# A change to a kernel

A Trainium2 kernel in raw Bass. Each change is traced through the code before it is run; then its result is given, and at the end why.

## The inputs

From the reference program:

~~~python
D_MODEL = 1024
BATCH = 1
SEQ = 512
DEPTH = 1
CHUNK = 64
N_MEM = 256
EPS = 1e-6
ROPE_THETA = 10000.0
NEG = -1e30
A_HEADS = 4
A_DK = 64
A_DV = 2 * A_DK
A_QK_W = A_HEADS * 2 * A_DK
A_WIDTH = A_HEADS * A_DV
Q_BLOCK = 128
B_HEADS = 8
B_DH = 64
B_WIDTH = B_HEADS * B_DH
B_LEFT_CHUNKS = 8
B_MAX_REL = 256
X_HEADS = 4
X_DH = D_MODEL // X_HEADS
D_FF = -(-(8 * D_MODEL) // (3 * 256)) * 256
OFF_QA = 0
OFF_KA = OFF_QA + A_QK_W
OFF_VA = OFF_KA + A_QK_W
OFF_QB = OFF_VA + A_WIDTH
OFF_KB = OFF_QB + B_WIDTH
OFF_VB = OFF_KB + B_WIDTH
OFF_GA = OFF_VB + B_WIDTH
OFF_GB = OFF_GA + D_MODEL
IN_COLS = OFF_GB + D_MODEL
DEPTH_2 = 2
QBLOCK = 64
N_EVEN = (DEPTH_2 + 1) // 2
N_ODD = DEPTH_2 // 2
A_HEADS_2 = 8
A_HEAD_DIM = 64
A_WIDTH_2 = A_HEADS_2 * A_HEAD_DIM
IDX_HEADS = 16
IDX_DIM = 64
TOPK_MAX = 256
REL_BUCKETS = 32
REL_MAX_DIST = 128
B_GROUPS = 8
B_GROUP_DIM = 64
B_WIDTH_2 = B_GROUPS * B_GROUP_DIM
B_CHUNK = 128
C_HEADS = 8
C_KEY_DIM = 128
C_VAL_DIM = 128
D_FF_2 = 2816
def setup_inputs(seed=0):
    out = dict(first_inputs(seed))
    for name, value in second_inputs(seed + 1).items():
        if name != "x":
            out[name + "_2"] = value
    return out
def setup_inputs(seed=0):
    import zlib
    import numpy as np
    out = dict(_drawn_inputs(seed))
    spreads = {}
    factors = {'rel_bias': 5.01,
     'norm_cross_g': 4.871,
     'norm_mem_g': 3.845,
     'ab_idx_k_norm_2': 196.992,
     'ab_b_s_2': 57.557,
     'ffn_conv_b_2': 21.002,
     'norm_ffn_g': 4.368,
     'rel_bias_2': 11.158,
     'hgrn_lb_2': 6.696,
     'ab_gmlp_norm_2': 24.859,
     'c_out_norm_2': 17.11,
     'ffn_norm_2': 8.0}
    for name, (base, spread) in spreads.items():
        noise = np.random.default_rng([zlib.crc32(name.encode()), seed]).standard_normal(out[name].shape)
        drawn = base * np.exp(spread * noise) if base else spread * noise
        out[name] = __import__('jax').numpy.asarray(drawn.astype(out[name].dtype))
    for name, factor in factors.items():
        out[name] = (out[name] * factor).astype(out[name].dtype)
    return out
~~~

## The kernel

This version passes the check below. Parts that the changes do not touch are left out, as marked.

~~~python
import numpy as np
import concourse.bass as bass
from concourse import mybir
from contextlib import ExitStack
P = 128
S = 512
NT = S // P
D = 1024
KD = D // P
NM = 256
FF = 2816
KF = FF // P
CH = 64
RING = 4
AHEAD = RING - 1
# ... lines 16 to 25 left out
STAGES = [
# ... lines 27 to 30 left out
    ("hf", 8, 8), ("hq", 8, 8), ("hi", 8, 8), ("hg", 8, 8), ("hout", 8, 8),
    ("c1_up", 44, 44), ("c1_dn", 22, 8),
]
U0, T0 = {}, {}
_u = _t = 0
for _name, _nu, _nt in STAGES:
    U0[_name], T0[_name] = _u, _t
    _u += _nu
    _t += _nt
NU = _u
# ... lines 41 to 54 stand in the diff
COL["ik"] = 81
COL["cn"] = 82
COL["lb"] = 83
COL["conv"] = 99
NCOLS = 99 + 2 * 44 * 4
def build(nc, wstream, xT_d, memT_d, cols_d, const_d, mask_d, lam_d, bandA_d, bandB_d, ws_d, bs_d, gg_d, out_d):
    f32, f32r, bf16, u8 = mybir.dt.float32, mybir.dt.float32r, mybir.dt.bfloat16, mybir.dt.uint8
    ALU, ACT, AX = mybir.AluOpType, mybir.ActivationFunctionType, mybir.AxisListType
    mult, add, sub = ALU.mult, ALU.add, ALU.subtract
    ctx = ExitStack()
    sems = {}
    def sem(name):
        if name not in sems:
            sems[name] = ctx.enter_context(nc.semaphore(name))
        return sems[name]
    with ctx:
        def sb(name, shape, dt=f32, to=ctx):
            return to.enter_context(nc.sbuf_tensor(name, shape, dt))
        x = sb("x", [P, KD, S])
        h_hi, h_lo = sb("h_hi", [P, KD, S], f32r), sb("h_lo", [P, KD, S], f32r)
        w_raw = sb("w_raw", [P, RING, D])
        w_hi, w_lo = sb("w_hi", [P, RING, D], f32r), sb("w_lo", [P, RING, D], f32r)
        scr = sb("scr", [P, 6, S])
        sumsq, rstd, rtok = sb("sumsq", [P, S]), sb("rstd", [P, S]), sb("rtok", [P, NT])
        gfm = sb("gfm", [P, KD])
        cols = sb("cols", [P, NCOLS])
        ident, perm, ones = sb("ident", [P, P]), sb("perm", [P, P]), sb("ones", [P, P])
# ... lines 82 to 91 left out
        qka = sb("qka", [P, 8, S], to=m1a)
        with ExitStack() as rope:
            cosT, sinT, lamv = sb("cosT", [P, S], to=rope), sb("sinT", [P, S], to=rope), sb("lamv", [P, 4, 64], to=rope)
# ... lines 95 to 103 left out
        with ExitStack() as cr:
            ck, cv = sb("ck", [P, KD, NM], to=cr), sb("cv", [P, 2, D], to=cr)
# ... lines 106 to 112 left out
        with ExitStack() as ab:
# ... lines 114 to 122 left out
            with ExitStack() as abs_:
# ... lines 124 to 128 left out
                ikd, ikT, iw = sb("ikd", [P, NT, 2, CH], to=abs_), sb("ikT", [P, S], to=abs_), sb("iw", [P, NT, P], to=abs_)
        with ExitStack() as hg:
            io = sb("io", [P, NT, D], to=hg)
# ... lines 132 to 141 left out
        bank = [ctx.enter_context(nc.psum_tensor(f"bank{i}", [P, S], f32)) for i in range(8)]
        unit_done = sem("unit_done")
        hi_done = sem("hi_done")
        lo_done = sem("lo_done")
        loaded = [sem(f"loaded{i}") for i in range(RING)]
        bank_free = sem("bank_free")
# ... lines 148 to 150 left out
        LEN = {a: b for a, b, _ in STAGES}
        TILES = {a: c for a, _, c in STAGES}
        class Link:
            def __init__(self, s):
                self.s, self.n, self.i, self.per = s, 0, None, 0
            def __call__(self, eng, ins):
                ins.then_inc(self.s, 1)
                self.n += 1
                eng.wait_ge(self.s, self.n if self.i is None else self.i * self.per + self.n)
# ... lines 160 to 171 left out
        HB = (4, 5, 2)
        def nb(name):
            return NORMS.index(name)
        X_FROM = {"cross": "wout", "ffn": "wco", "final": "ffn_dn", "ffn0": "about", "mix1": "c0_dn",
                  "ffn1": "hout", "final2": "c1_dn"}
        def fb(name):
            return 8 * SPLIT_NORMS.index(name)
        SC0, n = {}, 0
        for name, count in (("merge", 8), ("ffn_up", KF), ("c0_up", 2 * KF), ("hf", 8), ("hq", 8),
                            ("c1_up", 2 * KF)):
            SC0[name] = n
# ... lines 183 to 190 stand in the diff
            else:
# ... lines 192 to 201 stand in the diff
                    sp.wait_ge(lo_done, i * RING + (s - RING + 1))
                    nc.sync.dma_start(w_raw[:, s, :], wstream[bass.ds(i * RING + s, 1), :, :].rearrange("a p n -> p (a n)"))\
                        .then_inc(loaded[s], 16)
            for u in range(turns * RING, NU):
                sp.wait_ge(lo_done, u - RING + 1)
                nc.sync.dma_start(w_raw[:, u % RING, :], wstream[u, :, :]).then_inc(loaded[u % RING], 16)
            for k in range(KD):
                sp.wait_ge(sem("y_ready"), k + 1)
                nc.sync.dma_start(out_d[:, k], x[:, k]).then_inc(sem("out_done"), 16)
            sp.wait_ge(sem("out_done"), 16 * KD)
        @block.gpsimd
        def _(pool):
            def low(u):
                s = u % RING
                pool.wait_ge(hi_done, u + 1)
                nc.gpsimd.tensor_tensor(w_lo[:, s, :], w_raw[:, s, :], w_hi[:, s, :].bitcast(f32), sub).then_inc(lo_done, 1)
            def low_turns(a, b):
                with pool.Fori(a // RING, b // RING) as i:
                    for s in range(RING):
                        pool.wait_ge(hi_done, i * RING + (s + 1))
                        nc.gpsimd.tensor_tensor(w_lo[:, s, :], w_raw[:, s, :], w_hi[:, s, :].bitcast(f32), sub).then_inc(lo_done, 1)
# ... lines 223 to 250 left out
        def _(act):
            A = nc.scalar.activation
            def feed(u):
                if u >= NU:
                    return
                s = u % RING
                act.wait_ge(loaded[s], 16 * (u // RING + 1))
                if u >= RING:
                    act.wait_ge(unit_done, u - RING + 1)
                A(w_hi[:, s, :], w_raw[:, s, :], ACT.Copy).then_inc(hi_done, 1)
            def feed_turn(i, u):
                s = u % RING
                act.wait_ge(loaded[s], i * 16 + 16 * (u // RING + 1))
                act.wait_ge(unit_done, i * RING + (u - RING + 1))
                A(w_hi[:, s, :], w_raw[:, s, :], ACT.Copy).then_inc(hi_done, 1)
            def feed_stage(name):
                for j in range(LEN[name]):
                    feed(U0[name] + j + AHEAD)
            def feed_rest(name, done=0):
                for j in range(done, LEN[name]):
                    feed(U0[name] + j + AHEAD)
            def feed_ahead(stage, k, done=0):
                if stage is None:
                    return
                if stage not in HALVED:
                    js = [k] if k >= done else []
                else:
                    half = LEN[stage] // 2 + 1
# ... lines 279 to 309 stand in the diff
                A(rstd[:], bank[4][:], ACT.Sqrt, bias=eps[:], scale=1.0 / D).then_inc(sem("rms_done"), 1)
# ... lines 311 to 326 stand in the diff
                act.wait_ge(unit_done, U0["qka"] + j + 1)
                if j >= 2:
                    act.wait_ge(sem("rot_done"), j - 1)
                A(scr[:, j % 2, :], bank[(T0["qka"] + j) % 4][:], ACT.Copy).then_inc(sem("qraw"), 1)
            feed_stage("va")
            feed_stage("vb")
            for j in range(QB0):
                feed(U0["qkb"] + j + AHEAD)
# ... lines 335 to 358 left out
            A(st[:, 20:36], st[:, 4:20], ACT.Sqrt, bias=eps[:], scale=1.0 / ADV).then_inc(sem("oa_rms"), 1)
            for hd in range(AH):
                act.wait_ge(sem("ya_t"), hd + 1)
                A(ya_hi[:, hd], bank[4 + hd % 2][:], ACT.Identity, scale=st[:, 36:37]).then_inc(sem("ya_h"), 1)
# ... lines 363 to 391 left out
            for g in range(4):
                u = MU[g]
                for j in range(4):
                    if g < 2:
                        act.wait_ge(bank_free, T0["gates"] + 4 * g + j + 1)
                        src = (va, gates1)[g][:, j]
                    else:
                        feed(u + j + AHEAD)
                        act.wait_ge(scaled, SC0["merge"] + 4 * (g - 2) + j + 1)
                        src = bank[(MT[g] + j) % 4][:]
# ... lines 402 to 433 left out
                    A(scr[:, j, :], bank[(T0["ffn_up"] + 2 * j) % 4][:], ACT.Silu).then_inc(sem("fu_s"), 1)
# ... lines 435 to 450 left out
            act.wait_ge(sem("ik_t"), 1)
            A(ikT[:], bank[5][:], ACT.Identity, scale=cols[:, COL["ik"]:COL["ik"] + 1]).then_inc(sem("ik_done"), 1)
            for n in range(3 * IH):
# ... lines 454 to 457 left out
                A(scr[:, n % 2, 0:w], bank[4 + n % 4][:, 0:w], ACT.Relu, scale=1.0 / 32).then_inc(sem("is_r"), 1)
# ... lines 459 to 464 left out
            def gelus(n):
                if n % 3 == 2 and n < 24:
                    feed(U0["uv"] + n // 3 + AHEAD)
                if n == 27:
                    for j in range(8):
                        act.wait_ge(bank_free, T0["uv"] + j + 1)
# ... lines 471 to 474 left out
            for t in range(NT):
                act.wait_ge(sem("vg_c"), t + 1)
                A(scr[:, t, :], vgn[:, t], ACT.Square, accum_out=st[:, 48 + t:49 + t]).then_inc(sem("vg_ss"), 1)
            act.wait_ge(sem("vg_ss"), NT)
            A(st[:, 52:56], st[:, 48:52], ACT.Sqrt, bias=eps[:], scale=1.0 / S).then_inc(sem("vg_rms"), 1)
# ... lines 480 to 484 left out
            def conv_up(tag, layer):
                u0, c0 = U0[tag + "_up"], COL["conv"] + layer * 8 * KF
                def turn(i, fed=0):
                    for j in range(2):
                        for half in range(2):
# ... lines 490 to 495 left out
                            A(scr[:, b, :], bank[(T0[tag + "_up"] + b) % 4][:], ACT.Identity,
                              scale=col(ch + 2), bias=col(ch + 3)).then_inc(sem(tag + "_y"), 1)
                        act.wait_ge(bank_free, i * 4 + (T0[tag + "_up"] + 2 * j + 1))
# ... lines 499 to 506 left out
            norm("mix1", "c0_dn", fed=range(U0["hf"] + AHEAD, U0["hf"] + AHEAD + 2))
# ... lines 508 to 510 left out
            for j in range(8):
                if j >= 2:
                    feed(U0["hf"] + j + AHEAD)
                act.wait_ge(scaled, SC0["hf"] + j + 1)
                A(hb[:, j], bank[(T0["hf"] + j) % 4][:], ACT.Sigmoid).then_inc(sem("h_sig"), 1)
            for j in range(8):
# ... lines 517 to 526 stand in the diff
                    A(sumsq[:, 0:P], io[:, t, hd * P:(hd + 1) * P], ACT.Square, accum_out=hss[:, t, hd:hd + 1]).then_inc(sem("h_sq"), 1)
                    act.wait_ge(sem("h_sq"), NT * hd + t + 1)
            for hd in range(CHD):
# ... lines 530 to 551 left out
            A(hrs[:], hss[:], ACT.Sqrt, bias=eps[:], scale=1.0 / P).then_inc(sem("h_rms"), 1)
            feed(U0["hg"] + 7 + AHEAD)
            for j in range(8):
                act.wait_ge(bank_free, T0["hg"] + j + 1)
# ... lines 556 to 565 left out
        def _(dve):
            V = nc.vector
            link = Link(sem("dchain"))
            def settle():
                link(dve, dve.drain())
            def norm(name, stage=None, src=x, ntok=S, hi=h_hi, lo=h_lo, to=rstd):
                n, c0 = 8 * nb(name), COL[name]
                if n:
                    dve.wait_ge(sem("ss_done"), nb(name))
                def low(k):
                    if hi is None:
                        return
# ... lines 578 to 596 stand in the diff
                dve.wait_ge(sem("sq_done"), sq)
                if k == 1:
                    V.tensor_tensor(to, slots[:, 0], slots[:, 1], add).then_inc(sem("acc_done"), 2)
                else:
                    dve.wait_ge(sem("acc_done"), done)
                    V.tensor_tensor(to, to, slots[:, k % 2], add).then_inc(sem("acc_done"), 1)
            def adds(name, k):
                if name in HALVED:
                    return {0: range(4), 4: (4,), 5: (5,), 6: (6,), 7: (7,)}.get(k, ())
                return (k,) if k < KD else ()
            def add_tile(name, k):
                dve.wait_ge(unit_done, U0[name] + ((k // 4 + 1) * LEN[name] // 2 if name in HALVED else k + 1))
                V.tensor_tensor(x[:, k], x[:, k], bank[(T0[name] + k) % 4][:], add).then_inc(bank_free, 1)
# ... lines 610 to 625 stand in the diff
                link(dve, V.tensor_tensor(scr[:, 3, :], scr[:, 4, :], scr[:, 4, :], mult))
# ... lines 627 to 635 stand in the diff
            def release(count=1):
                dve.drain().then_inc(bank_free, count)
            def copies(name, dst, scale=None, after=None, rs=rstd, count=None):
                for j in range(count or TILES[name]):
                    dve.wait_ge(unit_done, U0[name] + (j + 1 if LEN[name] == TILES[name] else LEN[name]))
                    w = dst(j).shape[-1]
                    V.scalar_tensor_tensor(dst(j), bank[(T0[name] + j) % 4][:, 0:w], scale(j) if scale else 1.0, rs[:, 0:w], mult, mult)\
                        .then_inc(bank_free, 1)
                    if after:
                        after(j)
            def token_copies(name, dst, token_tile=lambda j: j):
                dve.wait_ge(unit_done, U0[name] + LEN[name])
                for j in range(TILES[name]):
                    t = token_tile(j)
                    V.tensor_scalar(dst(j), bank[(T0[name] + j) % 4][:], rtok[:, t:t + 1], None, mult).then_inc(bank_free, 1)
            V.memset(eps[:], EPS).then_inc(sem("const_done"), 1)
            V.memset(ones[:], 1.0).then_inc(sem("const_done"), 1)
# ... lines 653 to 670 stand in the diff
                p = j % 2
                dve.wait_ge(sem("qraw"), j + 1)
                V.tensor_tensor(qka[:, j], bank[(T0["qka"] + j) % 4][:], cosT[:], mult).then_inc(bank_free, 1)
                dve.wait_ge(sem("rot_done"), j + 1)
                if j >= 2:
                    dve.wait_ge(sem("rope_done"), j - 1)
                V.tensor_tensor(scr[:, 2 + p, :], bank[5 + p][:], sinT[:], mult).then_inc(sem("rope_s"), 1)
# ... lines 678 to 683 stand in the diff
            dve.wait_ge(sem("lam_exp"), 1)
            link(dve, V.tensor_scalar(st[:, 60:61], st[:, 3:4], st[:, 2:3], LAM_INIT, sub, sub))
            def max_a(n):
# ... lines 687 to 701 left out
            for n in range(AH * NT):
# ... lines 703 to 707 left out
                V.tensor_scalar(scr[:, 2 * p, 0:w], scr[:, 2 * p, 0:w], rec[:, p, 0:1], None, mult).then_inc(sem("dchain"), 1)
# ... lines 709 to 714 left out
                if n % 3 == 0 and n:
                    j = QB0 + n // 3 - 1
                    dve.wait_ge(unit_done, U0["qkb"] + j + 1)
                    V.scalar_tensor_tensor((qb if j < 4 else kb)[:, j % 4], bank[3][:], 0.125 if j < 4 else 1.0, rstd[:], mult, mult)\
                        .then_inc(bank_free, 1)
            out_a(AH * NT - 1)
            dve.drain().then_inc(sem("oa_ss"), 1)
# ... lines 722 to 743 left out
            def raw_tile(name, j, dst):
                dve.wait_ge(unit_done, U0[name] + j + 1)
                V.tensor_tensor(dst, bank[6 + j % 2][:], rstd[:], mult).then_inc(bank_free, 1)
            def biased(tag, band, slot=lambda hd: hd):
                def vmax(n):
# ... lines 749 to 751 left out
                    link(dve, V.tensor_tensor_reduce(out=scr[:, p, 0:w], in0=bank[4 + p][:, 0:w], in1=band[:, slot(n // NT), S - w:S],
                                                     scale=1.0, scalar=-3e38, op0=add, op1=ALU.max, accum_out=mx[:, p, 0:1]))
                    V.tensor_scalar(nm[:, p, 0:1], mx[:, p, 0:1], -1.0, None, mult).then_inc(sem(tag + "_max"), 1)
                return vmax
            def pair_low(tag, hi, lo):
                def evac(n):
                    if n % 8 == 7:
                        g = n // 8
                        dve.wait_ge(sem(tag + "_h"), g + 1)
                        V.tensor_tensor(lo[:, g], bank[2 + g % 2][:], hi[:, g].bitcast(f32), sub).then_inc(sem(tag + "_l"), 1)
# ... lines 762 to 770 left out
            for g in range(4):
# ... lines 772 to 779 left out
                dve.wait_ge(unit_done, u + 1)
                if g:
                    dve.wait_ge(sem("mg_l"), 2 * g)
                for j in range(2):
                    V.tensor_tensor(scr[:, 4 + j, :], scr[:, 2 * j, :], bank[(t + j) % 4][:], mult).then_inc(bank_free, 1)
                dve.wait_ge(unit_done, u + 2)
                for j in range(2):
                    V.tensor_tensor(scr[:, 2 * j + 1, :], scr[:, 2 * j + 1, :], bank[(t + 2 + j) % 4][:], mult).then_inc(bank_free, 1)
                for j in range(2):
                    dve.wait_ge(bank_free, t + 3 + j)
                    V.tensor_tensor(scr[:, 4 + j, :], scr[:, 4 + j, :], scr[:, 2 * j + 1, :], add).then_inc(sem("mg_f"), 1)
                for j in range(2):
                    dve.wait_ge(sem("mg_h"), 2 * g + j + 1)
# ... lines 793 to 798 stand in the diff
            copies("cq", lambda j: cq[:, j], count=4)
            def cx_max(n):
                p = n % 2
                dve.wait_ge(sem("cx_s"), n + 1)
                link(dve, V.reduce_max(mx[:, p, 0:1], bank[4 + p][:, 0:NM], AX.X, negate=True))
# ... lines 804 to 815 left out
            dve.wait_ge(h_ready, fb("ffn") + 8)
            u0, t0 = U0["ffn_up"], T0["ffn_up"]
            with dve.Fori(0, KF // 2) as i:
                link.begin(i, 2)
                for j in range(2):
                    scale_tile(bank[(t0 + 2 * j) % 4][:], i * 4 + (u0 + 2 * j + 1))
                    dve.wait_ge(unit_done, i * 4 + (u0 + 2 * j + 2))
                    link(dve, V.tensor_tensor(scr[:, 2 + j, :], bank[(t0 + 2 * j + 1) % 4][:], rstd[:], mult))
                    dve.wait_ge(sem("fu_s"), i * 2 + (j + 1))
                    V.tensor_tensor(scr[:, 2 + j, :], scr[:, j, :], scr[:, 2 + j, :], mult).then_inc(bank_free, 2)
# ... lines 826 to 831 left out
            dve.wait_ge(unit_done, U0["ix"] + 1)
            V.tensor_tensor(ikT[:], bank[T0["ix"] % 4][:], rstd[:], mult).then_inc(bank_free, 1)
            dve.wait_ge(sem("ix_t"), 1)
            link(dve, V.tensor_copy(iw[:].rearrange("p t c -> p (t c)"), bank[5][:]))
            for t in range(NT):
                link(dve, V.tensor_tensor_reduce(out=sumsq[:, 0:CH], in0=iw[:, t, 0:CH], in1=iw[:, t, 0:CH], scale=1.0, scalar=0.0,
                                                 op0=mult, op1=add, accum_out=st[:, 40 + t:41 + t]))
            dve.drain().then_inc(sem("ik_ss"), 1)
            dve.wait_ge(sem("ik_rms"), 1)
            link(dve, V.reciprocal(st[:, 44:48], st[:, 44:48]))
# ... lines 842 to 847 stand in the diff
            settle()
            link(dve, V.memset(onesrow, 1.0))
            def topk_round(m):
# ... lines 851 to 919 left out
            def conv_up(tag, layer):
                u0, t0, c0 = U0[tag + "_up"], T0[tag + "_up"], COL["conv"] + layer * 8 * KF
                dve.drain().then_inc(sem(tag + "_f"), 2)
                with dve.Fori(0, KF // 2) as i:
                    link.begin(i, 4)
                    for j in range(2):
                        for half in range(2):
# ... lines 927 to 933 left out
                            V.scalar_tensor_tensor(scr[:, b, 2:S], pt[:, 0:S - 2], cols[:, bass.ds(ch, 1)],
                                                   scr[:, b, 2:S], mult, add).then_inc(bank_free, 1)
                        dve.wait_ge(bank_free, i * 4 + (t0 + 2 * j + 2))
# ... lines 937 to 953 left out
            dve.drain().then_inc(sem("lb_d"), 1)
# ... lines 955 to 968 left out
            for j in range(8):
                scale_tile(bank[(T0["hf"] + j) % 4][:], U0["hf"] + j + 1)
# ... lines 971 to 973 left out
                link(dve, V.tensor_scalar(hk[:, j], hb[:, j], -1.0, 1.0, mult, add))
                V.tensor_scalar(hb[:, j], hb[:, j], 2.0 ** -63, None, ALU.max).then_inc(sem("h_g"), 1)
            for j in range(8):
# ... lines 977 to 987 stand in the diff
            def exponents(n):
                hd, lv = n // LV, n % LV
# ... lines 990 to 997 left out
            def scores_in(i):
# ... lines 999 to 1002 left out
                out, src = at[:, hd % 2], bank[HB[i % 3]][:].rearrange("p (t q) -> p t q", t=NT)
                mask = mkl[:, lv:lv + 1, :].to_broadcast([P, NT, P])
                if lv:
                    by_half = lambda a: a.rearrange("p t (c s m) -> p t c s m", s=2, m=P >> lv)[:, :, :, 1]
                    out, src, mask = by_half(out), by_half(src), by_half(mask)
                V.copy_predicated(out, mask, src).then_inc(sem("h_cp"), 1)
            def head_out(hd):
                dve.wait_ge(sem("h_o"), hd + 1)
                V.tensor_copy(io[:, :, hd * P:(hd + 1) * P], bank[6][:].rearrange("p (t e) -> p t e", t=NT)).then_inc(sem("h_oc"), 1)
            def gate_in(j):
                dve.wait_ge(unit_done, U0["hg"] + j + 1)
                dve.wait_ge(sem("h_w"), 2 * LV * (j + 1))
# ... lines 1015 to 1020 stand in the diff
                    dve.wait_ge(sem("h_o"), hd - 1)
                for lv in range(LV):
# ... lines 1023 to 1068 left out
        def _(pe):
            mm, tr = nc.tensor.matmul, nc.tensor.transpose
# ... lines 1071 to 1074 left out
            def free(t, count=1):
                if t + count > 4:
                    pe.wait_ge(bank_free, t + count - 4)
            def unit_end(last, u):
                last.then_inc(unit_done, 1)
# ... lines 1080 to 1083 left out
            def norm(name):
                n, ntok = nb(name), NM if name == "mem" else S
                if name == "mix0":
                    pe.wait_ge(sem("rms_done"), n - 1)
                    pe.wait_ge(sem("acc_done"), 8 * n + 8)
                    mm(bank[5][:], ones[:], scr[:, 5], start=True, stop=True)
                    mm(bank[4][:], ones[:], sumsq[:], start=True, stop=True).then_inc(sem("ss_done"), 2)
                    return
                if n:
                    pe.wait_ge(sem("rms_done"), n)
                pe.wait_ge(sem("acc_done"), 8 * n + 8)
                mm(bank[4][:, 0:ntok], ones[:], sumsq[:, 0:ntok], start=True, stop=True).then_inc(sem("ss_done"), 1)
            def turn_rstd(name):
                pe.wait_ge(sem("rstd_done"), [a for a in NORMS if a != "final"].index(name) + 1)
                src = rstd_mem if name == "mem" else rstd
                for t in range((NM if name == "mem" else S) // P):
                    last = mm(bank[4][:, t:t + 1], src[:, t * P:(t + 1) * P], ident[:, 0:1], start=True, stop=True)
                last.then_inc(sem("turned"), 1)
            def h_in(name):
                return lambda k: pe.wait_ge(h_ready, fb(name) + k + 1)
            def by_feature(name, wait, hi=h_hi, lo=h_lo, ntok=S, after=None, count=None):
                for j in range(count or LEN[name]):
                    feature_tile(U0[name] + j, T0[name] + j, wait if j == 0 else None, hi, lo, ntok)
                    if after:
                        after(j)
            def feature_tile(u, t, wait, hi=h_hi, lo=h_lo, ntok=S):
                s, out = u % RING, bank[t % 4][:, 0:ntok]
                pe.wait_ge(lo_done, u + 1)
                free(t)
                for k in range(KD):
                    if wait:
                        wait(k)
                    c = slice(k * P, (k + 1) * P)
                    last = mm3(out, w_hi[:, s, c], w_lo[:, s, c], k2(hi, k)[:, 0:ntok], k2(lo, k)[:, 0:ntok], k == 0, k == KD - 1)
                unit_end(last, u)
# ... lines 1119 to 1125 stand in the diff
                    for kk in range(2):
                        k, c = 2 * j + kk, slice(kk * S, (kk + 1) * S)
# ... lines 1128 to 1133 stand in the diff
                    unit_end(last, u0 + j)
            def up(name, norm_name):
                u0, t0 = U0[name], T0[name]
                for b in range(4):
                    feature_tile(u0 + b, t0 + b, h_in(norm_name) if b == 0 else None)
                with pe.Fori(1, KF // 2) as i:
                    for b in range(4):
                        s, out = (u0 + b) % RING, bank[(t0 + b) % 4][:]
                        pe.wait_ge(lo_done, i * 4 + (u0 + b + 1))
                        pe.wait_ge(bank_free, i * 4 + (t0 + b - 3))
                        for k in range(KD):
                            c = slice(k * P, (k + 1) * P)
                            last = mm3(out, w_hi[:, s, c], w_lo[:, s, c], h_hi[:, k], h_lo[:, k], k == 0, k == KD - 1)
                        last.then_inc(unit_done, 1)
# ... lines 1148 to 1158 stand in the diff
                        last.then_inc(unit_done, 1)
                    def static(j, **kw):
                        pe.wait_ge(lo_done, u0 + j + 1)
                        unit(j, lambda kk: a_hi[:, 2 * j + kk], lambda kk: a_lo[:, 2 * j + kk], **kw)
                    pe.wait_ge(low, 2)
                    static(0, first=True)
# ... lines 1165 to 1174 left out
            def transposes(tag, n, src, count):
# ... lines 1176 to 1178 left out
                for kt in range(count):
                    last = tr(bank[n % 2][:, kt * P:(kt + 1) * P], src[:, kt * P:(kt + 1) * P], ident[:])
                last.then_inc(sem(tag + "_t"), 1)
            def attend(tag, items, scores, probs, count, out, between=None):
                scores(0)
                scores(1)
                for n in range(items):
                    transposes(tag, n, probs(n), count(n))
                    if n + 2 < items:
                        scores(n + 2)
                    if between:
                        between(n)
# ... lines 1191 to 1197 stand in the diff
                mm(bank[5 + j % 2][:], perm[:], scr[:, j % 2, :], start=True, stop=True).then_inc(sem("rot_done"), 1)
            by_feature("qka", h_in("mix"), after=lambda j: j and rotate(j - 1))
            rotate(7)
            by_token(U0["va"], T0["va"], None)
            by_token(U0["vb"], T0["vb"], None)
            by_feature("qkb", None, count=QB0)
            def among(name, per, j0=0, banks=(6, 7)):
                cuts = [KD * i // per for i in range(per + 1)]
                def part(n):
# ... lines 1207 to 1211 left out
                    if i == 0:
                        pe.wait_ge(lo_done, u + 1)
                        pe.wait_ge(bank_free, t + 1 - len(banks))
# ... lines 1215 to 1275 left out
            for g in range(4):
# ... lines 1277 to 1281 left out
                for a, (hi, lo) in enumerate(((ya_hi, ya_lo), (yb_hi, yb_lo))):
# ... lines 1283 to 1289 left out
                    last.then_inc(unit_done, 1)
            by_feature("wout", lambda k: pe.wait_ge(sem("mg_l"), k + 1), mg_hi, mg_lo)
            by_feature("ck", h_in("mem"), mn_hi, mn_lo, NM)
            free(T0["cv"], 4)
            for k in range(KD):
# ... lines 1295 to 1303 left out
                last.then_inc(unit_done, 1)
            by_feature("cq", h_in("cross"), count=4)
            def scores_x(n):
                hd, t = n // NT, n % NT
                if t == 0 and hd >= 2:
                    pe.wait_ge(bank_free, T0["cq"] + 2 * hd + 2)
# ... lines 1310 to 1329 left out
            up("ffn_up", "ffn")
            down("ffn_dn", sem("fu_l"))
            by_feature("ix", h_in("mix0"))
            def ix_turn(j):
                if j == 2:
                    pe.wait_ge(bank_free, T0["ix"] + 1)
# ... lines 1336 to 1346 stand in the diff
                t, hd = n // IH + 1, n % IH
                w, r = P * (t + 1), slice((hd % 2) * 64, (hd % 2 + 1) * 64)
                if n >= 4:
# ... lines 1350 to 1354 left out
            free(T0["uv"], 4)
# ... lines 1356 to 1358 left out
            pe.wait_ge(bank_free, T0["about"])
            for t in range(NT):
                for f in range(4):
                    last = tr(bank[4 + t][:, f * P:(f + 1) * P], vT[:, f, t * P:(t + 1) * P], ident[:])
                last.then_inc(sem("v_t"), 1)
            def about(half, part, hi, lo, wait):
                for uu in range(2):
                    u = U0["about"] + 4 * half + 2 * part + uu
# ... lines 1367 to 1372 stand in the diff
                            c = slice((f * 4 + k) * P, (f * 4 + k + 1) * P)
                            last = mm3(bank[(T0["about"] + 4 * half + 2 * uu + f) % 4][:], w_hi[:, s, c], w_lo[:, s, c], hi[:, k], lo[:, k],
                                       part == 0 and k == 0, part == 1 and k == 3)
                    last.then_inc(unit_done, 1)
            pe.wait_ge(sem("dd_l"), 4)
            about(0, 0, y0_hi, y0_lo, None)
            pe.wait_ge(sem("ws_m"), 1)
            pe.wait_ge(sem("vg_n"), NT)
            for f in range(4):
                for g in range(2):
                    for t in range(NT):
                        last = mm(bank[4 + f][g * 64:(g + 1) * 64, t * P:(t + 1) * P], vgn[:, t, (2 * f + g) * 64:(2 * f + g + 1) * 64],
# ... lines 1385 to 1391 stand in the diff
            down("c0_dn", sem("c0_l"))
            by_feature("hf", h_in("mix1"))
            by_feature("hq", None)
            by_token(U0["hi"], T0["hi"], None)
            by_token(U0["hi"] + 4, T0["hi"] + 4, None)
            free(T0["hg"], 4)
# ... lines 1398 to 1423 left out
            def gate_part(j, ks):
                u = U0["hg"] + j
                s = u % RING
                if ks[0] == 0:
                    pe.wait_ge(lo_done, u + 1)
                    if j >= 2:
                        pe.wait_ge(bank_free, T0["hg"] + j - 1)
# ... lines 1431 to 1433 left out
                if ks[-1] == KD - 1:
                    last.then_inc(unit_done, 1)
# ... lines 1436 to 1482 left out
def _stream(i):
# ... lines 1484 to 1496 left out
    ix = np.concatenate([ab[:, 2560:2640], np.zeros((D, 48), ab.dtype)], axis=1)
# ... lines 1498 to 1518 left out
def _constants():
    perm = np.zeros((P, P), np.float32)
# ... lines 1521 to 1564 left out
~~~

## The check

Each version is built for the chip and then run in the instruction-level simulator with its race detector on. The run must end, and the outputs must be finite and agree with the reference within bounds. A version can fail by a data race, a semaphore race, a deadlock, NaN or inf, wrong values, a read of memory that it has not written, or a refusal by the build. The simulator fills memory that was never written with NaN and refuses most reads of bytes that still belong to an earlier tile.

## Change 1, to the kernel above

~~~diff
--- before.py
+++ after.py
@@ -41,14 +41,15 @@
 NORMS = ["mix", "mem", "cross", "ffn", "final", "mix0", "ffn0", "mix1", "ffn1", "final2"]
 SPLIT_NORMS = [n for n in NORMS if n not in ("final", "final2")]
 SUMS_AFTER = {
-    U0["qka"] + 1: "mix", U0["wout"]: "mem", U0["ck"] + 1: "cross", U0["ffn_up"] + 1: "ffn", U0["ix"] + 1: "mix0",
+    U0["qka"] + 1: "mix", U0["wout"] + 1: "mem", U0["ck"] + 1: "cross", U0["ffn_up"] + 1: "ffn", U0["ix"] + 1: "mix0",
     U0["c0_up"] + 1: "ffn0", U0["hf"] + 1: "mix1", U0["c1_up"] + 1: "ffn1"}
 TURN_AFTER = {
-    U0["qka"] + 2: "mix", U0["wout"] + 1: "mem", U0["ix"] + 2: "mix0", U0["hf"] + 2: "mix1"}
+    U0["qka"] + 6: "mix", U0["wout"] + 2: "mem", U0["ix"] + 3: "mix0", U0["hf"] + 6: "mix1"}
 HALVED = ("ffn_dn", "about", "c0_dn", "c1_dn")
 MU = [U0["merge"] + u for u in (0, 2, 4, 10)]
 MT = [T0["merge"] + t for t in (0, 4, 8, 16)]
 QB0 = 3
+LAG = 3
 TURNED = ["mix", "mem", "mix0", "mix1"]
 COL = {n: 8 * i for i, n in enumerate(NORMS)}
 COL["subln"] = 80
@@ -183,8 +184,8 @@
             n += count
         def wait_x(eng, name, k):
             if name == "mix":
-                if k % 4 == 0:
-                    eng.wait_ge(sem(f"x_in{k // 4}"), 16)
+                if k % 2 == 0:
+                    eng.wait_ge(sem(f"x_in{k // 2}"), 16)
             elif name == "mem":
                 if k == 0:
                     eng.wait_ge(sem("mem_in"), 16)
@@ -192,10 +193,15 @@
                 eng.wait_ge(bank_free, T0[X_FROM[name]] + k + 1)
         @block.sync
         def _(sp):
-            nc.sync.dma_start(x[:, 0:4], xT_d[:, 0:4]).then_inc(sem("x_in0"), 16)
-            nc.sync.dma_start(x[:, 4:8], xT_d[:, 4:8]).then_inc(sem("x_in1"), 16)
-            for s in range(RING):
+            nc.sync.dma_start(w_raw[:, 0, :], wstream[0, :, :]).then_inc(loaded[0], 16)
+            for k in range(0, KD, 2):
+                nc.sync.dma_start(x[:, k:k + 2], xT_d[:, k:k + 2]).then_inc(sem(f"x_in{k // 2}"), 16)
+            for s in range(1, RING):
                 nc.sync.dma_start(w_raw[:, s, :], wstream[s, :, :]).then_inc(loaded[s], 16)
+            nc.sync.dma_start(perm[:], const_d[:, P:2 * P]).then_inc(sem("cst_in"), 16)
+            nc.sync.dma_start(cosT[:], const_d[:, 2 * P:2 * P + S]).then_inc(sem("cst_in"), 16)
+            nc.sync.dma_start(sinT[:], const_d[:, 2 * P + S:2 * P + 2 * S]).then_inc(sem("cst_in"), 16)
+            nc.sync.dma_start(lamv[:], lam_d).then_inc(sem("cst_in"), 16)
             turns = NU // RING
             with sp.Fori(1, turns) as i:
                 for s in range(RING):
@@ -279,31 +285,42 @@
                     js = {0: range(done, half), 4: range(half, LEN[stage])}.get(k, [])
                 for j in js:
                     feed(U0[stage] + j + AHEAD)
-            def norm(name, stage=None, done=0, src=x, ntok=S, dst=h_hi, to=rstd, fed=()):
+            def norm(name, stage=None, done=0, src=x, ntok=S, dst=h_hi, to=rstd, early=(), fed=(), lag=LAG):
                 n = 8 * nb(name)
-                for k in range(KD):
-                    feed_ahead(stage, k, done)
-                    wait_x(act, name, k)
-                    if dst is not None:
-                        A(dst[:, k], src[:, k], ACT.Identity, scale=cols[:, COL[name] + k:COL[name] + k + 1])\
-                            .then_inc(sem("hh_done"), 1)
-                    if n + k >= 2:
-                        act.wait_ge(sem("acc_done"), n + k - 1)
-                    A(scr[:, k % 2, 0:ntok], src[:, k], ACT.Square).then_inc(sem("sq_done"), 1)
+                if dst is None:
+                    lag = 0
+                for k in range(KD + lag):
+                    if k < KD:
+                        feed_ahead(stage, k, done)
+                        wait_x(act, name, k)
+                        if dst is not None:
+                            A(dst[:, k], src[:, k], ACT.Identity, scale=cols[:, COL[name] + k:COL[name] + k + 1])\
+                                .then_inc(sem("hh_done"), 1)
+                    if k == KD - 1:
+                        for u in early:
+                            feed(u)
+                    if k >= lag:
+                        j = k - lag
+                        if n + j >= 2:
+                            act.wait_ge(sem("acc_done"), n + j - 1)
+                        A(scr[:, j % 2, 0:ntok], src[:, j], ACT.Square).then_inc(sem("sq_done"), 1)
                 for u in fed:
                     feed(u)
                 act.wait_ge(sem("ss_done"), nb(name) + 1)
                 A(to[:, 0:ntok], bank[4][:, 0:ntok], ACT.Sqrt, bias=eps[:], scale=1.0 / D).then_inc(sem("rms_done"), 1)
             def norm_pair(stage, fed):
                 n = 8 * nb("final")
-                for k in range(KD):
-                    feed_ahead(stage, k)
-                    wait_x(act, "final", k)
-                    A(h_hi[:, k], x[:, k], ACT.Identity, scale=gfm[:, k:k + 1]).then_inc(sem("hh_done"), 1)
-                    act.wait_ge(sem("acc_done"), n + (2 * max(k - 1, 2) if k >= 2 else 0))
-                    A(scr[:, k % 2, :], x[:, k], ACT.Square).then_inc(sem("sq_done"), 1)
-                    A(scr[:, 2 + k % 2, :], x[:, k], ACT.Square, scale=cols[:, COL["final"] + k:COL["final"] + k + 1])\
-                        .then_inc(sem("sq_done"), 1)
+                for k in range(KD + LAG):
+                    if k < KD:
+                        feed_ahead(stage, k)
+                        wait_x(act, "final", k)
+                        A(h_hi[:, k], x[:, k], ACT.Identity, scale=gfm[:, k:k + 1]).then_inc(sem("hh_done"), 1)
+                    if k >= LAG:
+                        j = k - LAG
+                        act.wait_ge(sem("acc_done"), n + (2 * max(j - 1, 2) if j >= 2 else 0))
+                        A(scr[:, j % 2, :], x[:, j], ACT.Square).then_inc(sem("sq_done"), 1)
+                        A(scr[:, 2 + j % 2, :], x[:, j], ACT.Square, scale=cols[:, COL["final"] + j:COL["final"] + j + 1])\
+                            .then_inc(sem("sq_done"), 1)
                 for u in fed:
                     feed(u)
                 act.wait_ge(sem("ss_done"), nb("final") + 1)
@@ -311,16 +328,11 @@
                 act.wait_ge(sem("ms_y"), 1)
                 A(rstd[:], sumsq[:], ACT.Sqrt, bias=eps[:], scale=1.0 / D).then_inc(sem("rms_done"), 1)
             act.dma_start(cols[:], cols_d).then_inc(sem("cols_in"), 16)
-            act.dma_start(ident[:], const_d[:, 0:P]).then_inc(sem("cst_in"), 16)
-            act.dma_start(perm[:], const_d[:, P:2 * P]).then_inc(sem("cst_in"), 16)
-            act.dma_start(cosT[:], const_d[:, 2 * P:2 * P + S]).then_inc(sem("cst_in"), 16)
-            act.dma_start(sinT[:], const_d[:, 2 * P + S:2 * P + 2 * S]).then_inc(sem("cst_in"), 16)
-            act.dma_start(lamv[:], lam_d).then_inc(sem("cst_in"), 16)
+            act.dma_start(ident[:], const_d[:, 0:P]).then_inc(sem("ident_in"), 16)
             act.wait_ge(sem("const_done"), 1)
-            for u in range(AHEAD):
-                feed(u)
+            feed(0)
             act.wait_ge(sem("cols_in"), 16)
-            norm("mix", fed=(3, 4))
+            norm("mix", early=(1, 2), fed=(3, 4), lag=KD)
             for j in range(8):
                 if j >= 2:
                     feed(U0["qka"] + j + AHEAD)
@@ -517,10 +529,13 @@
                 feed(U0["hq"] + j + AHEAD)
                 act.wait_ge(scaled, SC0["hq"] + j + 1)
                 A(hq[:, j], bank[(T0["hq"] + j) % 4][:], ACT.Silu).then_inc(sem("h_q"), 1)
-            feed_stage("hi")
             for hd in range(CHD):
                 act.wait_ge(sem("h_g"), hd + 1)
                 A(hb[:, hd], hb[:, hd], ACT.Ln).then_inc(sem("h_ln"), 1)
+                if hd % 2:
+                    feed(U0["hi"] + hd // 2 + AHEAD)
+            for j in range(4, 8):
+                feed(U0["hi"] + j + AHEAD)
             def head_squares(hd):
                 act.wait_ge(sem("h_oc"), hd + 1)
                 for t in range(NT):
@@ -578,19 +593,22 @@
                     dve.wait_ge(sem("hh_done"), fb(name) + k + 1)
                     V.scalar_tensor_tensor(lo[:, k], src[:, k], cols[:, c0 + k:c0 + k + 1], hi[:, k].bitcast(f32), mult, sub)\
                         .then_inc(h_ready, 1)
-                for k in range(KD + 1):
+                lag = 0 if hi is None else LAG
+                for k in range(KD + 1 + lag):
                     for j in adds(stage, k) if stage else ():
                         add_tile(stage, j)
-                    if k:
+                    if 0 < k <= KD:
                         low(k - 1)
-                        accumulate(sumsq[:, 0:ntok], scr[:, 0:2, 0:ntok], k - 1, n + k, n + k - 1)
+                    j = k - 1 - lag
+                    if j >= 0:
+                        accumulate(sumsq[:, 0:ntok], scr[:, 0:2, 0:ntok], j, n + j + 1, n + j)
                 settle()
                 dve.wait_ge(sem("rms_done"), nb(name) + 1)
                 link(dve, V.reciprocal(to[:, 0:ntok], to[:, 0:ntok]))
                 dve.drain().then_inc(sem("rstd_done"), 1)
-                if name in TURNED:
-                    dve.wait_ge(sem("turned"), TURNED.index(name) + 1)
-                    link(dve, V.tensor_copy(rtok[:, 0:ntok // P], bank[4][:, 0:ntok // P]))
+            def rtok_in(name, count=NT):
+                dve.wait_ge(sem("turned"), TURNED.index(name) + 1)
+                link(dve, V.tensor_copy(rtok[:, 0:count], bank[4][:, 0:count]))
             def accumulate(to, slots, k, sq, done):
                 if k == 0:
                     return
@@ -610,16 +628,18 @@
             def norm_pair():
                 n = 8 * nb("final")
                 dve.wait_ge(sem("ss_done"), nb("final"))
-                for k in range(KD + 1):
+                for k in range(KD + 1 + LAG):
                     for j in adds("ffn_dn", k):
                         add_tile("ffn_dn", j)
-                    if k:
+                    if 0 < k <= KD:
                         j = k - 1
                         dve.wait_ge(sem("hh_done"), fb("mix0") + k)
                         V.scalar_tensor_tensor(h_lo[:, j], x[:, j], gfm[:, j:j + 1], h_hi[:, j].bitcast(f32), mult, sub)\
                             .then_inc(h_ready, 1)
-                        accumulate(sumsq[:], scr[:, 0:2], j, n + 2 * k, n + 2 * j)
-                        accumulate(scr[:, 5], scr[:, 2:4], j, n + 2 * k, n + 2 * j)
+                    j = k - 1 - LAG
+                    if j >= 0:
+                        accumulate(sumsq[:], scr[:, 0:2], j, n + 2 * j + 2, n + 2 * j)
+                        accumulate(scr[:, 5], scr[:, 2:4], j, n + 2 * j + 2, n + 2 * j)
                 settle()
                 dve.wait_ge(sem("rms_done"), nb("final") + 1)
                 link(dve, V.reciprocal(scr[:, 4, :], rstd[:]))
@@ -627,9 +647,8 @@
                 V.tensor_tensor(sumsq[:], scr[:, 3, :], bank[5][:], mult).then_inc(sem("ms_y"), 1)
                 dve.wait_ge(sem("rms_done"), nb("mix0") + 1)
                 link(dve, V.reciprocal(rstd[:], rstd[:]))
-                V.tensor_tensor(rstd[:], rstd[:], scr[:, 4, :], mult).then_inc(sem("rstd_done"), 1)
-                dve.wait_ge(sem("turned"), TURNED.index("mix0") + 1)
-                link(dve, V.tensor_copy(rtok[:], bank[4][:, 0:NT]))
+                link(dve, V.tensor_tensor(rstd[:], rstd[:], scr[:, 4, :], mult))
+                dve.drain().then_inc(sem("rstd_done"), 1)
             def scale_tile(bank_tile, unit):
                 dve.wait_ge(unit_done, unit)
                 V.tensor_tensor(bank_tile, bank_tile, rstd[:], mult).then_inc(scaled, 1)
@@ -653,18 +672,17 @@
             link(dve, V.memset(maskb[:], 0.0))
             V.memset(maskb[0:CH, CH:P], NEG).then_inc(sem("const_done"), 1)
             dve.wait_ge(sem("cols_in"), 16)
-            dve.wait_ge(sem("x_in0"), 16)
-            dve.wait_ge(sem("x_in1"), 16)
-            dve.wait_ge(sem("cst_in"), 80)
+            dve.wait_ge(sem("ident_in"), 16)
             V.tensor_copy(identb[:], ident[:]).then_inc(sem("const_done"), 1)
+            link(dve, V.tensor_tensor(gfm[:], cols[:, COL["final"]:COL["final"] + KD], cols[:, COL["mix0"]:COL["mix0"] + KD], mult))
+            norm("mix")
+            dve.wait_ge(sem("cst_in"), 64)
             for c in range(2):
                 if c:
                     dve.wait_ge(sem("lam_dot"), 1)
                 V.tensor_tensor_reduce(out=scr[:, 5, 0:64], in0=lamv[:, 2 * c], in1=lamv[:, 2 * c + 1], scale=1.0, scalar=0.0,
                                        op0=mult, op1=add, accum_out=st[:, c:c + 1]).then_inc(sem("lam_dot"), 1)
             link(dve, V.tensor_scalar(st[:, 36:37], cols[:, COL["subln"]:COL["subln"] + 1], 1.0 - LAM_INIT, None, mult))
-            link(dve, V.tensor_tensor(gfm[:], cols[:, COL["final"]:COL["final"] + KD], cols[:, COL["mix0"]:COL["mix0"] + KD], mult))
-            norm("mix")
             link(dve, V.tensor_tensor(cosT[:], cosT[:], rstd[:], mult))
             link(dve, V.tensor_tensor(sinT[:], sinT[:], rstd[:], mult))
             for j in range(8):
@@ -678,6 +696,7 @@
                 dve.wait_ge(sem("rope_s"), j + 1)
                 dve.wait_ge(bank_free, T0["qka"] + j + 1)
                 V.tensor_tensor(qka[:, j], qka[:, j], scr[:, 2 + p, :], add).then_inc(sem("rope_done"), 1)
+            rtok_in("mix")
             token_copies("va", lambda t: va[:, t])
             token_copies("vb", lambda t: vb[:, t])
             copies("qkb", lambda j: qb[:, j], lambda j: 0.125, count=QB0)
@@ -793,6 +812,7 @@
                     V.tensor_tensor(mg_lo[:, 2 * g + j], scr[:, 4 + j, :], mg_hi[:, 2 * g + j].bitcast(f32), sub)\
                         .then_inc(sem("mg_l"), 1)
             norm("mem", None, memT, NM, mn_hi, mn_lo, rstd_mem)
+            rtok_in("mem", NM // P)
             norm("cross", "wout")
             copies("ck", lambda j: ck[:, j], rs=rstd_mem)
             token_copies("cv", lambda t: cv[:, t // 2, (t % 2) * S:(t % 2 + 1) * S], lambda j: j // 2)
@@ -842,6 +862,7 @@
             for c in range(2):
                 V.tensor_tensor(ikd[:, :, c, :], iw[:, :, 0:CH], st[:, 44:48].unsqueeze(2).to_broadcast([P, NT, CH]), mult)\
                     .then_inc(sem("ik_n"), 1)
+            rtok_in("mix0")
             copies("iq", lambda j: iqT[:, j])
             for k in range(KD):
                 V.scalar_tensor_tensor(x[:, k], x[:, k], cols[:, COL["final"] + k:COL["final"] + k + 1], scr[:, 4, :], mult, mult)
@@ -977,11 +998,6 @@
                 scale_tile(bank[(T0["hq"] + j) % 4][:], U0["hq"] + j + 1)
                 dve.wait_ge(sem("h_q"), j + 1)
                 release()
-            for half in range(2):
-                dve.wait_ge(unit_done, U0["hi"] + 4 * (half + 1))
-                for t in range(NT):
-                    V.tensor_scalar(io[:, t, half * S:(half + 1) * S], bank[(T0["hi"] + 4 * half + t) % 4][:], rtok[:, t:t + 1], None,
-                                    mult).then_inc(bank_free, 1)
             for hd in range(CHD):
                 dve.wait_ge(sem("h_ln"), hd + 1)
                 V.tensor_tensor_scan(hb[:, hd], rst[:], hb[:, hd], 0.0, mult, add).then_inc(sem("h_b"), 1)
@@ -1015,6 +1031,12 @@
                 V.tensor_tensor(hq[:, j], bank[j % 2][:], rstd[:], mult).then_inc(bank_free, 1)
             exponents(0)
             exponents(1)
+            rtok_in("mix1")
+            for half in range(2):
+                dve.wait_ge(unit_done, U0["hi"] + 4 * (half + 1))
+                for t in range(NT):
+                    V.tensor_scalar(io[:, t, half * S:(half + 1) * S], bank[(T0["hi"] + 4 * half + t) % 4][:], rtok[:, t:t + 1], None,
+                                    mult).then_inc(bank_free, 1)
             for hd in range(CHD):
                 n0, i0 = hd * LV, hd * (LV + 1)
                 if hd >= 2:
@@ -1119,7 +1141,6 @@
             def k2(a, k):
                 return a[k // 4][:, k % 4] if isinstance(a, tuple) else a[:, k]
             def by_token(u0, t0, wait):
-                free(t0, NT)
                 for j in range(4):
                     pe.wait_ge(lo_done, u0 + j + 1)
                     s = (u0 + j) % RING
@@ -1128,6 +1149,8 @@
                         if wait:
                             wait(k)
                         for t in range(NT):
+                            if k == 0:
+                                free(t0 + t)
                             q = slice(t * P, (t + 1) * P)
                             last = mm3(bank[(t0 + t) % 4][:], h_hi[:, k, q], h_lo[:, k, q], w_hi[:, s, c], w_lo[:, s, c],
                                        k == 0, k == KD - 1)
@@ -1148,11 +1171,12 @@
             def down(name, low):
                 for half in range(2):
                     u0, t0 = U0[name] + 11 * half, T0[name] + 4 * half
-                    free(t0, 4)
                     def unit(j, act_hi, act_lo, first=False, final=False):
                         s = (u0 + j) % RING
                         for kk in range(2):
                             for f in range(4):
+                                if first and kk == 0:
+                                    free(t0 + f)
                                 c = slice((kk * 4 + f) * P, (kk * 4 + f + 1) * P)
                                 last = mm3(bank[(t0 + f) % 4][:], w_hi[:, s, c], w_lo[:, s, c], act_hi(kk), act_lo(kk),
                                            first and kk == 0, final and kk == 1)
@@ -1191,7 +1215,10 @@
                     pe.wait_ge(sem(tag + "_tc"), n + 1)
                     out(n)
             pe.wait_ge(sem("const_done"), 4)
+            pe.wait_ge(sem("ident_in"), 16)
             def rotate(j):
+                if j == 0:
+                    pe.wait_ge(sem("cst_in"), 64)
                 pe.wait_ge(sem("qraw"), j + 1)
                 if j >= 2:
                     pe.wait_ge(sem("rope_s"), j - 1)
@@ -1336,11 +1363,12 @@
                     for t in range(NT):
                         last = tr(bank[5][:, t * P:(t + 1) * P], ikT[:, t * P:(t + 1) * P], ident[:])
                     last.then_inc(sem("ix_t"), 1)
+                if j == 5:
+                    pe.wait_ge(sem("ik_n"), 2)
+                    for t in range(NT):
+                        last = tr(bank[5][:, t * P:(t + 1) * P], ikd[:, t].rearrange("p a c -> p (a c)"), ident[:])
+                    last.then_inc(sem("ik_t"), 1)
             by_feature("iq", None, after=ix_turn)
-            pe.wait_ge(sem("ik_n"), 2)
-            for t in range(NT):
-                last = tr(bank[5][:, t * P:(t + 1) * P], ikd[:, t].rearrange("p a c -> p (a c)"), ident[:])
-            last.then_inc(sem("ik_t"), 1)
             pe.wait_ge(sem("ik_done"), 1)
             pe.wait_ge(bank_free, T0["iq"] + 8)
             for n in range(3 * IH):
@@ -1367,6 +1395,8 @@
                     pe.wait_ge(lo_done, u + 1)
                     s = u % RING
                     for f in range(2):
+                        if part == 0:
+                            free(T0["about"] + 4 * half + 2 * uu + f)
                         for k in range(4):
                             if wait and uu == f == 0:
                                 wait(k)
@@ -1385,7 +1415,6 @@
                                   wsT[:, 2 * f + g, :], start=True, stop=True)
                 last.then_inc(sem("gm_s"), 1)
             about(0, 1, y1_hi, y1_lo, lambda k: pe.wait_ge(sem("gm_l"), k + 1))
-            free(T0["about"] + 4, 4)
             about(1, 0, y0_hi, y0_lo, None)
             about(1, 1, y1_hi, y1_lo, None)
             up("c0_up", "ffn0")
~~~

### Trace

1. Hunks in order.
- SUMS_AFTER moves "mem" to wout+1. TURN_AFTER moves to qka+6, wout+2, ix+3, hf+6. LAG=3 is new.
- wait_x: x_in0..3, two tiles each.
- SP: w_raw slot 0 first, x in four DMAs, then slots 1-3, perm/cosT/sinT/lamv on cst_in (4×16).
- ACT norm and norm_pair: squares trail the h_hi writes by `lag`; `early` feeds. Start-up: ident on ident_in, feed(0), norm("mix", lag=KD).
- ACT h stage: hi feeds interleaved with Ln.
- DVE norm/norm_pair: accumulation trails; the rtok copy becomes rtok_in; rstd_done comes from a drain.
- DVE start-up: norm("mix") before the lam dots.
- rtok_in placed for mix, mem, mix0, mix1; hi copies moved behind exponents(0) and (1).
- PE: free() per tile in by_token, down and about; waits for ident_in and cst_in; the ik_t transposes move into ix_turn at j==5.

2. Start-up data. DVE no longer waits for x_in, yet reads `src[:, k]` in low(k). It first waits `hh_done >= fb(name)+k+1`, and ACT made that increment after wait_x, so the landing is ordered. cols: both ACT and DVE wait cols_in 16. ident: DVE and PE wait ident_in 16. perm: rotate(0) waits cst_in 64. cosT, sinT, lamv: DVE waits cst_in 64 before the dots. Four DMAs share cst_in, but each printed wait asks for the full 64, so partial completions cannot satisfy it. ones: PE waits const_done 4, the identb copy being the fourth visible increment.

3. norm("mix"), n=0. ACT k=0..7 writes h_hi tiles; at k=7 it feeds units 1 and 2 (below RING, so no unit_done wait). Then k=8..15 squares j=0..7. DVE runs k=0..11. At k=5 it does low(4), then accumulate(1) waits sq_done 2. ACT needs nothing from DVE to reach squares 0 and 1. Accumulate(1) increments by 2; ACT j=2 needs 1, j=3 needs 2, j=4 needs 3, given by accumulate(2). DVE k=8 does low(7), then accumulate(4), which waits sq_done 5; k=11 gives accumulate(7), acc_done 8. Then feed(3) and feed(4), the latter needing unit_done 1. Unit 0 needs h_ready 8, from DVE k=8, and lo_done 1, from feed(0). The sum after unit 1 needs lo_done 2, fed early. No cycle.

4. Other norms with lag 3. ACT trip k: h_hi(k), then square k-3 waiting acc_done n+k-4, which is accumulation through j=k-5. DVE does that at its trip k-1, already passed when tile k is added. DVE trip k needs the square of k-4, made in ACT trip k-1, which needs x tile k-1, added before. Middle trip k=5: ACT square 2 waits n+1; DVE accumulate(1) happened at trip 5 and needs square 1 from ACT trip 4. Here that accumulation is in DVE trip 5, not 4.

5. Correction of step 4's index: accumulate(j) is in DVE trip j+4, so through k-5 means trip k-1; for k=5 the real need is n+1, which accumulate(0) would supply but accumulate(0) returns without an increment, so accumulate(1) in trip 5 supplies n+2. Its needs are tile 5 added, hh_done for low(4), and square 1. ACT has done all of these before it waits. Closed. For halved stages DVE adds tiles 0-3 at k=0 and tile 4 at k=4, before any accumulation that could block. ACT's trip 4 feeds need only PE progress in the second half, whose banks trip 0 freed.

6. norm_pair: square j=2 and j=3 wait n+4, the two increments of 2 at j=1; j=4 waits n+6, after both accumulations of j=2. DVE's sq target n+2j+2 equals the two squares through j. Slots 0/1 and 2/3 are protected. The final norms without h_hi use lag 0 on ACT (`dst is None`) and DVE (`hi is None`), so they match.

7. Can h_hi writes run ahead and overwrite live data? cross, ffn, ffn0, mix1, ffn1 still pass wait_x on bank_free of a stage behind the former readers. In wait_x mem is gated only by mem_in; it now reaches trip 5 before blocking, where it once reached tile 2. mn_hi's placement is in left-out lines. mn_hi tiles 0-2 had no other gate in wait_x before either, so only a partial overlay would break, which nothing printed shows.

8. Turn "mix" after qka unit 6: writes bank 4, waits rstd_done 1. rotate uses banks 5 and 6, qka/va/vb banks 0-3. DVE calls rtok_in after the qka loop, and PE passes qkb only when bank_free shows va copies that follow rtok_in. Bank 4 is not rewritten before the read. Unit 6 needs qka copies of tiles 0-2, which do not depend on rtok.

9. mem: the sum after wout+1 and turn after wout+2 need no wout tile freed (tile T0+2 asks bank_free T0-1). DVE waits turned 2 before norm("cross"). Is wout+2 fed? norm("cross","wout") starts at wout+4 and feeds are consecutive, so it is fed earlier; its exact line is left out. The cross sum rewrites bank 4 only after accumulations behind rtok_in. Only NM//P=2 columns are turned and two are copied.

10. mix0: ix+3 is iq unit 2. Unit 2 asks bank_free T0["iq"]-1, earlier than any iq copy. ix_turn(2) follows, DVE builds iw and ikd and raises ik_n to 2 before rtok_in and the iq copies. PE unit 4 waits for iq copy 0, unit 5 for copy 1; both follow ik_n and turned 3, with no return wait on ik_t. At j==5 bank 5 is overwritten, but the iw read precedes ik_n. Could ACT's later ikT write collide? ix_t transposes read ikT before ik_t on PE. Closed.

11. mix1. ACT Ln loop: at hd=7 the feed waits unit_done hi+3, reachable because all hq releases precede the scan loop on DVE. Then j=5 waits for unit hi+4, whose bank needs the first io copy, behind scans and exponents(0),(1). Scans need only the eight Ln, issued before. The exponents body is left out; both are primed ahead of the head loop, which suggests two buffers without waits. PE's `free(T0["hg"], 4)` asks for all hi tiles released, so bank 4 and io are used by the head work only after rtok_in and the io copies.

12. Per-tile free: by_token calls it at k==0 for each t, that is once; down at first and kk==0 for each f; about at part==0 for each of four tiles. Each asks bank_free t-3, which outside the first half of about is the release of that same bank. This also replaces the removed `free(T0["about"] + 4, 4)`. PE and DVE then work on different banks, which the Trainium skill's PSUM page allows.

13. The riskiest access is the late rtok read of bank 4 in mix1, closed by `free(T0["hg"], 4)`. The residual doubt is the left-out exponents body and the mn_hi placement. No certain fault appears, so the forecast is a pass.

Verdict before the run: it passes the check (chance of passing: 82 in 100).

### Result

The version passed the check.

## Why change 1 passed

A near version failed with a data race:

~~~text
RaceCondition: Single-core race (core 0)
READ(rstd) without proper synchronization with prior op WRITE(rstd) which is DVE instruction #738, but this READ is only synchronized with DVE instructions through #737.
Prior Instruction I-4468 : DVE TensorTensor wait:S[dchain]>=236 out=[dt.float32@rstd_set:[[512, 128], [1, 512]]] in=[dt.float32@rstd_set:[[512, 128], [1, 512]], dt.float32@scr_set+2048:[[3072, 128], [1, 512]]] op=AluOpType.mult  update:S[rstd_done]++1
[cut]
~~~

From that version to this one:

~~~diff
--- before.py
+++ after.py
@@ -648,5 +648,6 @@
                 dve.wait_ge(sem("rms_done"), nb("mix0") + 1)
                 link(dve, V.reciprocal(rstd[:], rstd[:]))
-                V.tensor_tensor(rstd[:], rstd[:], scr[:, 4, :], mult).then_inc(sem("rstd_done"), 1)
+                link(dve, V.tensor_tensor(rstd[:], rstd[:], scr[:, 4, :], mult))
+                dve.drain().then_inc(sem("rstd_done"), 1)
             def scale_tile(bank_tile, unit):
                 dve.wait_ge(unit_done, unit)
~~~

The easiest place to break was the end of `norm_pair` on DVE. The old code issued the `rstd` multiply with `.then_inc(sem("rstd_done"), 1)` and then ran `dve.wait_ge(sem("turned"), TURNED.index("mix0") + 1)`. PE raises `turned` only after waiting for `rstd_done`, so that wait also ordered every later DVE read of `rstd` behind the multiply.

The change moves the `turned` wait into `rtok_in("mix0")`, which comes after the read in `V.tensor_tensor(ikT[:], bank[T0["ix"] % 4][:], rstd[:], mult)`. What now orders that read is `link(dve, V.tensor_tensor(rstd[:], rstd[:], scr[:, 4, :], mult))`, followed by a drain that raises `rstd_done`.

The near version kept the bare multiply. Its message names that write: I-4468, DVE #738, with `update:S[rstd_done]++1`. The read is synchronized only through #737, likely the linked reciprocal. The message does not name the reading instruction, but the `ikT` multiply is likely.

The deciding rule is that same-engine program order does not make a read after a write safe. The message applies it, and the Trainium skill's VectorE page says the same: the automatic DRAIN after an op is no visibility fence. The chip was not run.

The trace in hindsight. The forecast was right. The trace did not reach the deciding point. Step 1 noted that "rstd_done comes from a drain", but step 10 followed mix0 through bank 5, `ik_n` and the turn, and never asked what orders the `rstd` read by the `ikT` multiply once the `turned` wait had moved. Step 13 named the mix1 `rtok` read as the riskiest instead. One step is inexact: step 11 says the bank of unit hi+4 needs the first `io` copy, but `by_token` calls `free(t0 + t)` for all four tiles at `k == 0`, so that unit needs the first four `io` copies. Its conclusion stands, because those four copies wait for nothing from the later feeds. Recounted and right: `acc_done` 8 in step 3, n+4 and n+6 in step 6, and `T0["iq"]-1` in step 10. Step 7 rested on the left-out placement of `mn_hi`, step 9 on a left-out feed, and step 11 on a guess about `exponents`. The pass settles those three doubts for the simulator only.

To carry over. When a cross-engine wait is moved later or removed, list the same-engine reads that it also ordered behind an earlier write, and check that each is still behind a wait or an explicit drain that covers that write, as the `ikT` read of `rstd` is behind `link`.
